# A change to a kernel

A Trainium2 kernel in raw Bass. Each change is traced through the code before it is run; then its result is given, and at the end why.

## The inputs

From the reference program:

~~~python
D_MODEL = 1024
BATCH = 1
SEQ = 256
DEPTH = 2
CHUNK = 64
Q_BLOCK = 128
NORM_EPS = 1e-6
RWKV_HEADS = 8
RWKV_HEAD_DIM = 64
RWKV_WIDTH = RWKV_HEADS * RWKV_HEAD_DIM
DECAY_LORA = 64
ICLR_LORA = 64
GATE_LORA = 128
DECAY_SCALE = math.exp(-0.5)
LNX_EPS = 64e-5
MLA_HEADS = 8
Q_LORA = 384
KV_LORA = 256
QK_NOPE = 64
QK_ROPE = 32
V_HEAD = 64
ROPE_THETA = 10000.0
D_FF = 2816
N_EXPERTS = 8
TOP_K = 2
D_FF_EXPERT = 3584
N_DENSE = (DEPTH + 1) // 2
N_MOE = DEPTH // 2
SHIFT_SIZES = (RWKV_WIDTH, RWKV_WIDTH, RWKV_WIDTH, DECAY_LORA, ICLR_LORA, GATE_LORA)
REST_SIZES = (Q_LORA, KV_LORA, QK_ROPE, D_MODEL, D_MODEL)
SHIFT_WIDTH = sum(SHIFT_SIZES)
IN_WIDTH = SHIFT_WIDTH + sum(REST_SIZES)
HEAD_DIM = 64
A_HEADS = 8
IDX_HEADS = 4
IDX_DIM = 64
TOPK_MAX = 256
B_HEADS = 4
B_VDIM = 2 * HEAD_DIM
D_A = A_HEADS * HEAD_DIM
D_B = B_HEADS * B_VDIM
FFN_HIDDEN = -(-8 * D_MODEL // (3 * 256)) * 256
EPS = 1e-6
DENSE_Q_BLOCK = 128
SPARSE_Q_BLOCK = 32
POS_OFFSET_MAX = 4096
def setup_inputs(seed=0):
    out = dict(first_inputs(seed))
    for name, value in second_inputs(seed + 1).items():
        if name != "x":
            out[name + "_2"] = value
    return out
def setup_inputs(seed=0):
    import zlib
    import numpy as np
    out = dict(_drawn_inputs(seed))
    spreads = {}
    factors = {'a0': 3.275,
     'k_k': 4.222,
     'lnx_g': 3.534,
     'lnx_b': 4.752,
     'q_norm': 7.506,
     'kv_norm': 3.501,
     'router_b': 3.096,
     'a_q_norm_2': 8.0,
     'a_k_norm_2': 8.0,
     'idx_k_norm_2': 3.684,
     'b_q_norm_2': 4.416,
     'b_k_norm_2': 4.991,
     'b_subln_2': 3.488}
    for name, (base, spread) in spreads.items():
        noise = np.random.default_rng([zlib.crc32(name.encode()), seed]).standard_normal(out[name].shape)
        drawn = base * np.exp(spread * noise) if base else spread * noise
        out[name] = __import__('jax').numpy.asarray(drawn.astype(out[name].dtype))
    for name, factor in factors.items():
        out[name] = (out[name] * factor).astype(out[name].dtype)
    return out
~~~

## The kernel

This version passes the check below. Parts that the changes do not touch are left out, as marked.

~~~python
import math
from contextlib import ExitStack
import numpy as np
import concourse.bass as bass
import concourse.mybir as mybir
F32 = mybir.dt.float32
I32 = mybir.dt.int32
ALU = mybir.AluOpType
ACT = mybir.ActivationFunctionType
AX = mybir.AxisListType
P = 128
T = 256
TT = T // P
D = 1024
KD = D // P
# ... lines 16 to 22 left out
SHIFT_M = 14
SHIFT_W = SHIFT_M * P
FF = 2816
FF_E = 3584
EXPERTS = 8
FW = 256
SLOTS = 6
NB = 4
MLA_SCALE = 96 ** -0.5
HEAD_SCALE = 64 ** -0.5
# ... lines 33 to 45 stand in the diff
V1 = {}
_at = 0
for _n, _w in [("ada_b0", 24), ("ada_b1", 24), ("norm_mix", 8), ("norm_ffn", 8), ("tshift_mu", 14), ("w0", 4),
# ... lines 49 to 66 left out
def constants():
    k = np.zeros((P, NCONST), np.float32)
    def put(name, a, rows=slice(0, P)):
        at, w = CONST[name]
        k[rows, at:at + w] = a
# ... lines 72 to 92 left out
    put("mla", np.where(kk // CHUNK <= q // CHUNK, 0, NEG))
    put("causal", np.where(kk <= q, 0, NEG))
    put("reset", (np.arange(T) % CHUNK != 0)[None, :])
    f = np.zeros((P, 2), np.float32)
    f32, f64 = np.float32(10000) ** (-np.arange(0, 32, 2, dtype=np.float32) / np.float32(32)), \
        np.float32(1) / np.float32(10000) ** (np.arange(0, 64, 2, dtype=np.float32) / np.float32(64))
# ... lines 99 to 104 stand in the diff
        self.n, self.pos, self.done, self.per = n, 0, [0] * n, 0
    def next(self):
        b = self.pos % self.n
        self.pos += 1
        k = self.done[b]
        self.done[b] += 1
        return b, k, self.per
    def start(self, per):
        self.pos = -(-self.pos // self.n) * self.n
        self.before, self.per = list(self.done), per
    def end(self, trips):
        assert all(d - b == self.per for d, b in zip(self.done, self.before))
        self.per = 0
        self.done = [b + trips * (d - b) for b, d in zip(self.before, self.done)]
def build(nc, A, out):
    ctx = ExitStack()
    with ctx:
        def sb(name, shape, dt=F32):
            return ctx.enter_context(nc.sbuf_tensor(name, shape, dt))
        def sem(name):
            return ctx.enter_context(nc.semaphore(name))
# ... lines 126 to 129 left out
        ones = sb("ones", [P, P])
# ... lines 131 to 134 left out
        sh = sb("sh", [P, SHIFT_M, T])
        qa = sb("qa", [P, 6, T])
        sg = sb("sg", [P, 16, T])
        state = sb("state", [P, RJ, 64])
        xrhs = sb("xrhs", [P, 512])
        mod = sb("mod", [P, 24])
        mod_next = sb("mod_next", [P, 24])
        gain = sb("gain", [P, 8])
        csil = sb("csil", [P, 8])
        small = sb("small", [P, 128])
        pc = sb("pc", [P, RJ, NCH])
# ... lines 146 to 151 stand in the diff
        ring_used = [sem(f"ring_used{i}") for i in range(SLOTS)]
# ... lines 153 to 162 stand in the diff
        h_ready = sem("h_ready")
        headscaled = sem("headscaled")
        kk_ready = sem("kk_ready")
# ... lines 166 to 177 left out
        router_exp = sem("router_exp")
# ... lines 179 to 195 left out
        sent, heard, used_banks = {}, {}, {}
        def one(name):
            sent[name] = sent.get(name, 0) + 1
            return 1
        def counts_of(who):
            reg, steps = [None], [0]
            def count(k, per):
                return k + reg[0] * per if per else k
            def next_of(name, per=1):
                k = heard[who, name] = heard.get((who, name), 0) + per
                return k
            def read_out(key):
                b, k, per = used_banks[key]
                return drained[b], count(k + 1, per)
            def full(key):
                b, k, per = used_banks[key]
                return filled[b], count(k + 1, per)
            def stepped():
                steps[0] += 1
                return steps[0]
            return reg, count, next_of, read_out, full, stepped
        def psum_of(key):
            return bank[used_banks[key][0]]
        def reader_of(key):
            return drained[used_banks[key][0]]
        W4 = w4[:, :]
        def slot4(i, n=1):
            return W4[:, i * 1024:(i + n) * 1024]
        def tiles(i, n):
            return W4[:, i * 1024:i * 1024 + n * T].rearrange("p (j t) -> p j t", t=T)
        def heads4(i):
            return slot4(i).rearrange("p (h t) -> p h t", t=P)
        def c(name, lo=0, hi=None):
            a, w = CONST[name]
            return con[:, a + lo:a + (w if hi is None else hi)]
        def over(ap, n):
            return ap.unsqueeze(1).to_broadcast([ap.shape[0], n, ap.shape[-1]])
        ident, blk = c("ident"), c("blk")
# ... lines 234 to 258 left out
        rs = tiles(2, 8)
        mrg1 = tiles(12, 8)
        qraw, qsin, qrot, krot = tiles(0, 8), tiles(2, 8), tiles(4, 8), tiles(6, 8)
        mvn = slot4(8).rearrange("p (a n) -> p a n", a=TT)
        sm1, pb1, pT1 = (slot4(i)[:, 0:768].rearrange("p (b n) -> p b n", b=2) for i in (9, 10, 11))
        oT1 = tiles(15, 4)
# ... lines 265 to 272 stand in the diff
        rl = W4[:, 12 * 1024:12 * 1024 + 1536].rearrange("p (h n) -> p h n", h=4)
        sc, wk, gt, eq = (W4[:, 14 * 1024 + i * 384:14 * 1024 + (i + 1) * 384] for i in range(4))
        selm = W4[:, 14 * 1024 + 1536:14 * 1024 + 1920]
        cs_ = W4[:, 13 * 1024 + 512:13 * 1024 + 896]
        sm2, pT2 = (slot4(i)[:, 0:768].rearrange("p (b n) -> p b n", b=2) for i in (16, 17))
        pb2 = W4[:, 0:1536].rearrange("p (b n) -> p b n", b=4)
# ... lines 279 to 285 stand in the diff
            if tag[0] == "A":
                return sm2, pb2, pT2, oA2, selm, HEAD_SCALE, 8, 1
            return sm2, pb2, pT2, oB2, c("causal"), HEAD_SCALE, 4, 2
        block = ctx.enter_context(nc.Block())
        @block.tensor
        def _(pe):
            reg, count, next_of, read_out, full, stepped = counts_of("pe")
            banks, slots = Turns(NB), Turns(SLOTS)
            release = []
            def mm(o, lhsT, rhs, start=True, stop=True, last=False, skip=False):
                ins = nc.tensor.matmul(o, lhsT, rhs, start=start, stop=stop, skip_group_check=skip)
                if release and not last:
                    ins.then_inc(ring_used[release.pop(0)], 1)
                return ins
            def take(key):
                b, k, per = used_banks[key] = banks.next()
                if k or per:
                    pe.wait_ge(drained[b], count(k, per))
                return bank[b], filled[b]
            def piece(kc, n=None):
                s, k, per = slots.next()
                n = n or 2048 // kc
                pe.wait_ge(ring_loaded[s], count(k + 1, per) * 16)
                return s, (lambda k0, lo, hi: ring[:, s, k0 * n + lo:k0 * n + hi])
            def contract(o, kt, lhs, rhs):
                for k in range(kt):
                    ins = mm(o, lhs(k), rhs(k), k == 0, k == kt - 1, last=k == kt - 1)
                return ins
            def sumsq(tag, groups):
                pe.wait_ge(squared, next_of("squared"))
                for g, js in enumerate(groups):
                    t, f = take(tag + (g,))
                    contract(t[:, 0:T], len(js), lambda k: ones[:, :], lambda k: sq[:, js[k], :]).then_inc(f, 1)
# ... lines 319 to 342 left out
            def attention(tag, q_of, k_of, v_of, rows):
# ... lines 344 to 350 left out
                for hd in range(n):
# ... lines 352 to 366 left out
                    mm(t[rows(hd), P:T], v_of(hd, 1), pT[:, hd % 2, T:T + P], False, True, last=True,
                       skip=True).then_inc(f, 1)
            def project(tag, kt, src):
                n = 2048 // kt
                for q in range(D // n):
                    s, w = piece(kt)
                    for m in range(n // P):
                        t, f = take(tag + (q * (n // P) + m,))
                        contract(t[:, 0:T], kt, lambda k: w(k, m * P, m * P + P), lambda k: src[:, k, :]).then_inc(f, 1)
                    release.append(s)
            def ffn_up(key):
                s1, w1 = piece(8)
                s3, w3 = piece(8)
# ... lines 380 to 387 left out
            def ffn_down(key, b):
                s2, w2 = piece(2)
                for k in range(2):
                    pe.wait_ge(*read_out(key + (k,)))
                    for m in range(KD):
                        ins = mm(accum[:, m, :], w2(k, m * P, m * P + P), hid[:, b, k, :], False, False,
                                 last=(k == 1 and m == KD - 1), skip=True)
                ins.then_inc(ring_used[s2], 1)
# ... lines 396 to 401 left out
            def ffn(key, trips, per, rest):
                for b in range(4):
                    mm(accum[:, 2 * b:2 * b + 2, :].rearrange("p m t -> p (m t)"), zeros[:, :], con[:, 0:512],
                       True, False, skip=True)
                assert not release
                slots.start(3 * per // SLOTS), banks.start(2 * per // NB)
                with pe.Fori(0, trips) as i:
                    reg[0] = i
                    ffn_steps(key + ("loop",), per)
                slots.end(trips), banks.end(trips)
# ... lines 412 to 417 stand in the diff
                t, f = take(("vec", v))
                nc.tensor.transpose(t[:, 0:P], vrow[:, v, :], ident).then_inc(f, 1)
            pe.wait_ge(x_in, next_of("x_in", 16))
            for k in range(0, KD, 2):
                t, f = take(("xT", k))
# ... lines 423 to 428 left out
            for l in range(2):
# ... lines 430 to 433 left out
                for i, (n, ms) in enumerate(B1_PIECES):
# ... lines 435 to 437 left out
                    for lo, M in ms:
                        t, f = take(("in", l, at))
                        contract(t[0:M, 0:T], KD, lambda k: w(k, lo, lo + M), lambda k: h[:, k, :]).then_inc(f, 1)
# ... lines 441 to 444 left out
                for name, r in (("w", slice(0, 64)), ("a", slice(64, 128))):
                    for j in range(RJ):
                        t, f = take((name, l, j))
                        mm(t[:, 0:T], up[r, 0, j * P:(j + 1) * P], sh[r, 12, :], last=True).then_inc(f, 1)
                pe.wait_ge(sig_g, next_of("sig_g"))
                for j in range(RJ):
                    t, f = take(("g", l, j))
                    mm(t[:, 0:T], up[:, 1, j * P:(j + 1) * P], sh[:, 13, :], last=True).then_inc(f, 1)
# ... lines 453 to 462 left out
                for a in range(TT):
                    ts = slice(a * P, (a + 1) * P)
# ... lines 465 to 541 left out
                for half in range(2):
# ... lines 543 to 545 left out
                    for i in range(4):
# ... lines 547 to 549 left out
                        if hd:
                            pe.wait_ge(*read_out(("q", l, hd - 1)))
                            t, f = take(("qrot", l, hd - 1))
                            mm(t[0:96, 0:T], c("rot96")[0:96, :], qraw[0:96, hd - 1, :], last=True).then_inc(f, 1)
# ... lines 554 to 556 left out
                mm(t[0:96, 0:T], c("rot96")[0:96, :], qraw[0:96, 7, :], last=True).then_inc(f, 1)
                s, w = piece(2)
                for i in range(8):
                    t, f = take(("kn_", l, i))
                    contract(t[0:64, 0:T], 2, lambda k: w(k, i * P, i * P + 64), lambda k: qa[:, 3 + k, :]).then_inc(f, 1)
# ... lines 562 to 567 left out
                mm(t[0:96, 0:T], c("rot96")[0:96, :], qa[0:96, 5, :], last=True).then_inc(f, 1)
# ... lines 569 to 575 left out
                pe.wait_ge(*read_out(("mla", l, "o", 7)))
# ... lines 577 to 581 left out
                if l == 0:
                    ffn(("ffn", 0), FF // FW // 4, 4, FF // FW % 4)
                else:
                    pe.wait_ge(router_in, next_of("router_in", 32))
                    for a in range(TT):
                        t, f = take(("logits", a))
# ... lines 588 to 601 stand in the diff
            t, f = take(("lam",))
            mm(t[:, 0:4], ones[0:64, :], small[0:64, 0:4], last=True).then_inc(f, 1)
            pe.wait_ge(x_ready, next_of("x_ready"))
            for l in range(2):
                sumsq(("m1", l), [range(KD)])
                nat, gate = 0, 0
                for i, (n, kind) in enumerate(B2_PIECES):
# ... lines 609 to 627 left out
                    else:
                        for m in range(2):
                            t, f = take(("gt", l, gate) if kind == "gate" else ("tr", l, kind + m))
                            gate += kind == "gate"
                            contract(t[:, 0:T], KD, lambda k: w(k, m * P, m * P + P), lambda k: h[:, k, :]).then_inc(f, 1)
# ... lines 633 to 673 left out
        def _(act):
            reg, count, next_of, read_out, full, stepped = counts_of("act")
            def fn(o, i, f, **kw):
                return nc.scalar.activation(o, i, f, **kw)
# ... lines 678 to 712 left out
            def gated_hidden(key, n):
                for i in range(n):
                    for m in range(2):
                        act.wait_ge(*full(key + (i, m)))
                        t = psum_of(key + (i, m))
                        fn(sil[:, (2 * i + m) % 4, :], t[:, 0:T], ACT.Silu).then_inc(silu_ready, 1)
            def ffn(key, trips, per, rest):
                with act.Fori(0, trips) as i:
                    reg[0] = i
                    gated_hidden(key + ("loop",), per)
                if rest:
                    gated_hidden(key + ("rest",), rest)
# ... lines 725 to 735 left out
            for l in range(2):
# ... lines 737 to 793 left out
                for ch in range(NCH):
                    for par in range(2):
# ... lines 796 to 798 left out
                        fn(yT[r, :, ch * 64:ch * 64 + 64], t[r, 0:T].rearrange("p (j t) -> p j t", t=64),
                                 ACT.Copy).then_inc(reader_of(("Y", l, ch, par)), 1)
# ... lines 801 to 805 left out
                fn(ysq[:, :, :], yT[:, :, :], ACT.Square).then_inc(squared, one("squared"))
# ... lines 807 to 825 left out
                if l == 0:
                    ffn(("ffn", 0), FF // FW // 4, 4, FF // FW % 4)
                else:
                    act.wait_ge(logits_ready, next_of("logits_ready"))
# ... lines 830 to 840 stand in the diff
            act.wait_ge(*full(("lam",)))
            nc.scalar.activation(small[:, 4:8], psum_of(("lam",))[:, 0:4], ACT.Exp
                                 ).then_inc(reader_of(("lam",)), 1)
# ... lines 844 to 903 left out
        def _(dve):
            reg, count, next_of, read_out, full, stepped = counts_of("dve")
            gates = Turns(1)
            V = nc.vector
            def tt(o, a, b, op):
                return V.tensor_tensor(o, a, b, op)
            def ts(o, a, s1, s2=None, op0=ALU.mult, op1=ALU.add):
                return V.tensor_scalar(o, a, s1, s2, op0, op1) if s2 is not None else V.tensor_scalar(o, a, s1, None, op0)
            def stt(o, a, s, b, op0, op1):
                return V.scalar_tensor_tensor(out=o, in0=a, scalar=s, in1=b, op0=op0, op1=op1)
            MUL, ADD, SUB = ALU.mult, ALU.add, ALU.subtract
# ... lines 915 to 950 left out
            def attention(tag, lam=None):
# ... lines 952 to 962 left out
                def normed(u):
# ... lines 964 to 969 left out
                    if comps == 2 and u % 2:
                        ts(r, r, lam).then_inc(dve_step, 1)
# ... lines 972 to 974 left out
                        stt(p0[:, P:3 * P], p[:, P:3 * P], r[:, 1:2], p0[:, P:3 * P], MUL, ADD).then_inc(probs, one("probs"))
# ... lines 976 to 988 left out
            def pick(s, m, k, gt_, eq_, cum_, st):
                ts(gt_, s, m, op0=ALU.is_gt).then_inc(dve_step, 1)
                dve.wait_ge(dve_step, stepped())
                ts(eq_, s, m, op0=ALU.is_equal).then_inc(dve_step, 1)
                dve.wait_ge(dve_step, stepped())
                V.tensor_reduce(small[:, st:st + 1], gt_, AX.X, ADD).then_inc(dve_step, 1)
                dve.wait_ge(dve_step, stepped())
                ts(small[:, st:st + 1], small[:, st:st + 1], -1.0, float(k)).then_inc(dve_step, 1)
                dve.wait_ge(dve_step, stepped())
                n = s.shape[-1]
                V.tensor_tensor_scan(cum_, c("reset")[:, 1:2].to_broadcast([P, n]), eq_, 0.0, MUL, ADD).then_inc(dve_step, 1)
                dve.wait_ge(dve_step, stepped())
                ts(cum_, cum_, small[:, st:st + 1], op0=ALU.is_le).then_inc(dve_step, 1)
                dve.wait_ge(dve_step, stepped())
                tt(eq_, eq_, cum_, MUL).then_inc(dve_step, 1)
# ... lines 1004 to 1010 stand in the diff
                        dve.wait_ge(*full(key + (i, m)))
# ... lines 1012 to 1033 stand in the diff
            for v in range(3):
                dve.wait_ge(*full(("vec", v)))
                t = psum_of(("vec", v))
                V.tensor_copy(pv[:, v, :], t[:, 0:P]).then_inc(reader_of(("vec", v)), 1)
            dve.wait_ge(pos_in, next_of("pos_in", 32))
            V.tensor_copy(pos_f[:, 0:2, :], pos_i[:, :, :]).then_inc(dve_step, 1)
            dve.wait_ge(dve_step, stepped())
            for b in range(2):
                for k, (add_turn, add_angle) in enumerate(((0.25, math.pi / 2), (0.0, 0.0))):
                    o = turn[:, 2 * b + k, :]
                    n_ = turns[:, 0, :]
                    ts(o, pos_f[:, b, :], c("freq")[:, b:b + 1]).then_inc(dve_step, 1)
                    dve.wait_ge(dve_step, stepped())
                    ts(n_, o, 1.0 / TWO_PI, add_turn).then_inc(dve_step, 1)
                    dve.wait_ge(dve_step, stepped())
                    ts(n_, n_, ROUND, op0=ADD).then_inc(dve_step, 1)
                    dve.wait_ge(dve_step, stepped())
                    ts(n_, n_, -ROUND, op0=ADD).then_inc(dve_step, 1)
                    dve.wait_ge(dve_step, stepped())
                    stt(o, n_, -TWO_PI_HI, o, MUL, ADD).then_inc(dve_step, 1)
                    dve.wait_ge(dve_step, stepped())
                    stt(o, n_, -(TWO_PI - TWO_PI_HI), o, MUL, ADD).then_inc(dve_step, 1)
                    dve.wait_ge(dve_step, stepped())
                    ts(o, o, add_angle, op0=ADD).then_inc(dve_step, 1)
                    dve.wait_ge(dve_step, stepped())
                    ts(o, o, 3.1415925, -3.1415925, ALU.min, ALU.max).then_inc(dve_step, 1)
                    dve.wait_ge(dve_step, stepped())
            ts(small[:, 126:127], turn[:, 0, 0:1], 1.0).then_inc(angles, one("angles"))
            for k in range(0, KD, 2):
                dve.wait_ge(*full(("xT", k)))
                t = psum_of(("xT", k))
                V.tensor_copy(x[:, k:k + 2, :], t[:, 0:512].rearrange("p (j t) -> p j t", t=T)).then_inc(reader_of(("xT", k)), 1)
            dve.wait_ge(*read_out(("xT", 6)))
            dve.wait_ge(sines, next_of("sines"))
            for l in range(2):
# ... lines 1069 to 1086 left out
                    ins = V.tensor_tensor_scan(cum[:, j, :], c("reset"), dec[:, j, :], 0.0, MUL, ADD)
# ... lines 1088 to 1226 left out
                V.tensor_copy(krot[pe_rows, :, :], kpe[pe_rows, 0:1, :].to_broadcast([32, 8, T])).then_inc(roped, one("roped"))
# ... lines 1228 to 1230 left out
                if l == 0:
                    dve.wait_ge(mod_full, next_of("mod_full"))
                    tt(mod_next[:, :], accum[:, 2, 0:24], col1(1, "ada_b0", 0, 24), ADD).then_inc(dve_step, 1)
                    dve.wait_ge(dve_step, stepped())
                for m in range(KD):
                    dve.wait_ge(*full(("yb", l, m)))
                    t = psum_of(("yb", l, m))
                    tt(tmp1[:, m % 4, :], t[:, 0:T], sg[:, 8 + m, :], MUL).then_inc(reader_of(("yb", l, m)), 1)
# ... lines 1239 to 1241 left out
                for m in range(KD):
                    dve.wait_ge(*full(("wo", l, m)))
                    t = psum_of(("wo", l, m))
                    stt(x[:, m, :], t[:, 0:T], mod[:, 16 + m:17 + m], x[:, m, :], MUL, ADD).then_inc(reader_of(("wo", l, m)), 1)
# ... lines 1246 to 1250 left out
                else:
                    for a in range(TT):
                        dve.wait_ge(*full(("logits", a)))
                        t = psum_of(("logits", a))
                        V.tensor_copy(router["lg"](a), t[:, 0:8]).then_inc(reader_of(("logits", a)), 1)
                        dve.wait_ge(*read_out(("logits", a)))
                        V.max(router["m8"](a), router["lg"](a)).then_inc(dve_step, 1)
                        dve.wait_ge(dve_step, stepped())
                        ins = ts(small[:, 24 + a:25 + a], router["m8"](a)[:, 0:1], -1.0)
                        if a == 0:
# ... lines 1261 to 1285 stand in the diff
            full_norm(("nf", 0), x, col1(0, "norm_final", 0, 8), None).then_inc(dve_step, 1)
            dve.wait_ge(dve_step, stepped())
            dl = [[col2(l, "diff_lambda", i)[0:64, :] for i in range(4)] for l in range(2)]
            for l in range(2):
                for i in range(2):
                    ins = tt(small[0:64, 2 * l + i:2 * l + i + 1], dl[l][2 * i], dl[l][2 * i + 1], MUL)
            ins.then_inc(lam_prod, one("lam_prod"))
            dve.wait_ge(*read_out(("lam",)))
            for l in range(2):
                tt(small[:, 8 + l:9 + l], small[:, 5 + 2 * l:6 + 2 * l], small[:, 4 + 2 * l:5 + 2 * l], SUB).then_inc(dve_step, 1)
                dve.wait_ge(dve_step, stepped())
                ts(small[:, 8 + l:9 + l], small[:, 8 + l:9 + l], -LAM_INIT[l], op0=ADD).then_inc(dve_step, 1)
                dve.wait_ge(dve_step, stepped())
            ts(small[:, 124:125], small[:, 8:9], 1.0).then_inc(x_ready, one("x_ready"))
            for l in range(2):
                full_norm(("m1", l, 0), h, col2(l, "attn_norm", 0, 8), None).then_inc(h_ready, one("h_ready"))
                for g, n in HN_GROUPS:
# ... lines 1303 to 1309 left out
                    dve.wait_ge(headscaled, sent["headscaled"])
# ... lines 1311 to 1328 left out
                for lo, hi, a in ((0, P, 0), (P, 3 * P, 1)):
# ... lines 1330 to 1339 left out
                    m8 = small[:, 48:56]
# ... lines 1341 to 1381 left out
        def _(sp_):
            reg, count, next_of, read_out, full, stepped = counts_of("sp")
            slots = Turns(SLOTS)
            def load(src, kc, n):
                s, k, per = slots.next()
                if k or per:
                    sp_.wait_ge(ring_used[s], k + reg[0] * per if per else k)
                sp_.dma_start(ring[:, s, 0:kc * n].rearrange("p (c n) -> p c n", c=kc), src).then_inc(ring_loaded[s], 16)
# ... lines 1390 to 1398 left out
            def ffn_pieces(n, w1, w3, w2, f0):
                def down(q):
                    load(w2(q)[bass.ds(f0(q), FW), :].rearrange("(c p) n -> p c n", p=P), 2, D)
                for q in range(n):
                    load(rows(w1(q))[:, :, bass.ds(f0(q), FW)], 8, FW)
                    load(rows(w3(q))[:, :, bass.ds(f0(q), FW)], 8, FW)
                    if q:
                        down(q - 1)
                down(n - 1)
            def ffn(w1, w3, w2, trips, per, rest):
                slots.start(3 * per // SLOTS)
                with sp_.Fori(0, trips) as i:
                    reg[0] = i
                    ffn_pieces(per, lambda q: w1, lambda q: w3, lambda q: w2, lambda q: i * (per * FW) + q * FW)
                slots.end(trips)
                if rest:
                    ffn_pieces(rest, lambda q: w1, lambda q: w3, lambda q: w2, lambda q: (trips * per + q) * FW)
            for l in range(2):
# ... lines 1417 to 1426 left out
                load(rows(A["w_kvb"][l]), 2, 1024)
                if l == 0:
                    modulation(1, 0)
                matrix(A["mla_out"][l], 4)
                matrix(A["w_o"][l], 8)
# ... lines 1432 to 1443 stand in the diff
                    load(rows(A["w_in_2"][l])[:, :, at:at + n], 8, n)
                    at += n
# ... lines 1446 to 1451 left out
        def _(pool):
            def vector_in(v, row, src, n=P, col=0):
                r = src.shape[0] if len(src.shape) == 2 else 1
                pool.dma_start(vrow[row:row + r, v, col:col + n],
                               src if len(src.shape) == 2 else src.unsqueeze(0)).then_inc(vectors_in, 16)
# ... lines 1457 to 1476 left out
            for l in range(2):
                if l:
                    b, k, _ = used_banks["g", 0, 3]
# ... lines 1480 to 1501 left out
    arrays, A = {}, {}
# ... lines 1503 to 1505 left out
        A[name] = nc.dram_tensor(f"in_{name}_dram", a.shape, _mybir.dt.from_np(a.dtype), kind="ExternalInput").ap()
# ... lines 1507 to 1510 left out
~~~

## The check

Each version is built for the chip and then run in the instruction-level simulator with its race detector on. The run must end, and the outputs must be finite and agree with the reference within bounds. A version can fail by a data race, a semaphore race, a deadlock, NaN or inf, wrong values, a read of memory that it has not written, or a refusal by the build. The simulator fills memory that was never written with NaN and refuses most reads of bytes that still belong to an earlier tile.

## Change 1, to the kernel above

~~~diff
--- before.py
+++ after.py
@@ -33,13 +33,22 @@
 K_SEL = 64
 NEG = -1.0e30
 GONE = -3.0e38
+RANK_TILES = [2, 2, 2, 1, 1, 1, 1, 1]
+JOBS = [(r, t) for r, n in enumerate(RANK_TILES) for t in range(n)]
+JOB_OF = {rt: j for j, rt in enumerate(JOBS)}
+NJ = len(JOBS)
+CHUNKS_E = FF_E // FW
+UNITS = [(r, i) for r in range(EXPERTS) for i in range(CHUNKS_E)]
+GATHER = [(0, 512), (512, 1024), (1024, NJ * P)]
+UNSEL = 1024.0
 TWO_PI = 2 * math.pi
 TWO_PI_HI = 6.28125
 ROUND = 1.5 * 2 ** 23
 CONST = {}
 _at = 0
 for _n, _w in [("ident", P), ("blk", P), ("strict", P), ("incl", P), ("lvl0t", P), ("lvl", 6 * P),
-               ("rot64", P), ("rot96", 96), ("mla", 384), ("causal", 384), ("reset", T), ("freq", 2)]:
+               ("rot64", P), ("rot96", 96), ("mla", 384), ("causal", 384), ("reset", T), ("freq", 2),
+               ("tri", P), ("iota", T), ("iota_p", 2), ("index", EXPERTS)]:
     CONST[_n] = (_at, _w)
     _at += _w
 NCONST = _at
@@ -99,6 +108,10 @@
     f[64:96, 0] = np.tile(f32, 2)
     f[:, 1] = np.tile(f64, 4)
     put("freq", f)
+    put("tri", i < j)
+    put("iota", np.arange(T)[None, :] + 0 * i)
+    put("iota_p", i + P * np.arange(2)[None, :])
+    put("index", np.arange(EXPERTS)[None, :] + 0 * i)
     return k
 class Turns:
     def __init__(self, n):
@@ -146,6 +159,7 @@
         iwt = sb("iwt", [P, TT, 4])
         up = sb("up", [P, 2, 512])
         rt = sb("rt", [P, 72])
+        rank_ids = sb("rank_ids", [P, EXPERTS], I32)
         bank = [ctx.enter_context(nc.psum_tensor(f"bank{i}", [P, 512], F32)) for i in range(NB)]
         accum = ctx.enter_context(nc.psum_tensor("accum", [P, KD, T], F32))
         ring_loaded = [sem(f"ring_loaded{i}") for i in range(SLOTS)]
@@ -153,10 +167,12 @@
         filled = [sem(f"filled{i}") for i in range(NB)]
         drained = [sem(f"drained{i}") for i in range(NB)]
         dve_step, act_step = sem("dve_step"), sem("act_step")
-        silu_ready, gate_half = sem("silu_ready"), sem("gate_half")
+        silu_ready = sem("silu_ready")
         acc_full = sem("acc_full")
         angles = sem("angles")
-        combined = sem("combined")
+        selected, ids_ready, grouped, weighted = sem("selected"), sem("ids_ready"), sem("grouped"), sem("weighted")
+        cw_copied = sem("cw_copied")
+        y_full, y_drained = sem("y_full"), sem("y_drained")
         consts_in = sem("consts_in")
         cum_ready = sem("cum_ready")
         exps = sem("exps")
@@ -265,8 +281,27 @@
         tmp1 = tiles(16, 4)
         kpe = tiles(17, 4)
         hid = tiles(0, 4).rearrange("p (b m) t -> p b m t", b=2)
-        sil, half3 = tiles(1, 4), tiles(2, 4)
-        cb = tiles(4, 8)
+        sil = tiles(1, 4)
+        hgT = W4[:, 0:KD * NJ * P].rearrange("p (k s) -> p k s", k=KD)
+        y_at = KD * NJ * P
+        h_nat = W4[:, y_at + 4096:y_at + 6144].rearrange("p (a n) -> p a n", a=TT)
+        pick_in = W4[:, y_at + 6144:y_at + 6144 + TT * NJ * P].rearrange("p (a s) -> p a s", a=TT)
+        pick_out = sh[:, 0:NJ, :]
+        sil_e, hid_e, hidT = sg[:, 8:12, :], sg[:, 12:16, :], qa[:, 0:4, :]
+        rk = up[:, 0, :]
+        oneh, rtmp8 = (rk[:, i:i + 64].rearrange("p (r e) -> p r e", e=EXPERTS) for i in (128, 192))
+        def y_of(j):
+            if j < 9:
+                return W4[:, y_at + j * 1024:y_at + (j + 1) * 1024]
+            return sg[:, 4 * (j - 9):4 * (j - 9) + 4, :].rearrange("p j t -> p (j t)")
+        def y_bank(r, t):
+            return t if RANK_TILES[r] == 2 else r % 2
+        def y_acc(r, t):
+            b = y_bank(r, t)
+            return accum[:, 4 * b:4 * b + 4, :].rearrange("p j t -> p (j t)")
+        def y_before(r):
+            mine = {y_bank(r, t) for t in range(RANK_TILES[r])}
+            return max([j + 1 for j, (q, t) in enumerate(JOBS) if q < r and y_bank(q, t) in mine], default=0)
         qk, qkr = tiles(0, 20), tiles(5, 20)
         avn, bvn = (slot4(i).rearrange("p (a n) -> p a n", a=TT) for i in (10, 11))
         rs2, rtmp = tiles(12, 4), tiles(13, 4)
@@ -279,7 +314,10 @@
         oA2, oB2 = tiles(18, 4), tiles(19, 4)
         mrg2, tmp2 = tiles(12, 8), tiles(14, 4)
         router = dict(lg=lambda a: small[:, 32 + 8 * a:40 + 8 * a], m8=lambda a: small[:, 48 + 8 * a:56 + 8 * a],
-                      e=lambda a: small[:, 64 + 8 * a:72 + 8 * a], comb=lambda a: small[:, 104 + 8 * a:112 + 8 * a])
+                      e=lambda a: small[:, 64 + 8 * a:72 + 8 * a], comb=lambda a: small[:, 104 + 8 * a:112 + 8 * a],
+                      sel=lambda a: rk[:, 8 * a:8 * a + 8], pos=lambda a: rk[:, 16 + 8 * a:24 + 8 * a],
+                      posr=lambda a: rk[:, 48 + 8 * a:56 + 8 * a], cwr=lambda a: rk[:, 64 + 8 * a:72 + 8 * a],
+                      unsel=rk[:, 96:112], key=rk[:, 32:40], rank=rk[:, 40:48], ids=rk[:, 80:88])
         def attention_plan(tag):
             if tag[0] == "mla":
                 return sm1, pb1, pT1, oT1, c("mla"), MLA_SCALE, 8, 1
@@ -412,6 +450,96 @@
                 if rest:
                     ffn_steps(key + ("rest",), rest)
                 mm(accum[:, 7, :], zeros[:, :], con[:, 0:T], False, True, last=True, skip=True).then_inc(acc_full, one("acc_full"))
+            def expert_up(r, i):
+                ts = [take(("gu", r, i, t)) for t in range(RANK_TILES[r])]
+                s1, w1 = piece(8)
+                for t, (b, _) in enumerate(ts):
+                    j = JOB_OF[r, t]
+                    for k in range(KD):
+                        ins = mm(b[:, 0:FW], hgT[:, k, j * P:(j + 1) * P], w1(k, 0, FW), k == 0, k == KD - 1)
+                release.append(s1)
+                s3, w3 = piece(8)
+                for t, (b, f) in enumerate(ts):
+                    j = JOB_OF[r, t]
+                    for k in range(KD):
+                        ins = mm(b[:, FW:2 * FW], hgT[:, k, j * P:(j + 1) * P], w3(k, 0, FW), k == 0, k == KD - 1,
+                                 last=k == KD - 1)
+                    ins.then_inc(f, 1)
+                release.append(s3)
+            def expert_turn(r, i):
+                for t in range(RANK_TILES[r]):
+                    pe.wait_ge(*read_out(("gu", r, i, t)))
+                    b, f = take(("ht", r, i, t))
+                    for m in range(2):
+                        ins = nc.tensor.transpose(b[:, m * P:(m + 1) * P],
+                                                  hid_e[:, 2 * (i % 2) + t, m * P:(m + 1) * P], ident)
+                    ins.then_inc(f, 1)
+            def expert_down(r, i):
+                if i == 0 and y_before(r):
+                    pe.wait_ge(y_drained, y_before(r))
+                s2, w2 = piece(2)
+                for t in range(RANK_TILES[r]):
+                    pe.wait_ge(*read_out(("ht", r, i, t)))
+                    for k in range(2):
+                        for n in range(2):
+                            ins = mm(y_acc(r, t)[:, n * 512:(n + 1) * 512],
+                                     hidT[:, 2 * (i % 2) + t, k * P:(k + 1) * P], w2(k, n * 512, (n + 1) * 512),
+                                     i == 0 and k == 0, i == CHUNKS_E - 1 and k == 1, last=k == 1 and n == 1, skip=True)
+                    if i == CHUNKS_E - 1:
+                        ins.then_inc(y_full, one("y_full"))
+                release.append(s2)
+            def combine(m, js):
+                for j in js:
+                    ins = mm(accum[:, m, :], y_of(j)[:, m * P:(m + 1) * P], pick_out[:, j, :], j == 0, j == NJ - 1,
+                             last=j == NJ - 1, skip=True)
+                return ins
+            def experts():
+                for a in range(TT):
+                    for g in range(2):
+                        t, f = take(("hnat", a, g))
+                        for i in range(4):
+                            ins = nc.tensor.transpose(t[:, i * P:(i + 1) * P], h[:, g * 4 + i, a * P:(a + 1) * P], ident)
+                        ins.then_inc(f, 1)
+                pe.wait_ge(selected, next_of("selected"))
+                t, f = take(("pos",))
+                mm(t[:, 0:8], c("tri"), router["sel"](0), last=True)
+                mm(t[:, 8:16], c("tri"), router["sel"](1), True, False, last=True)
+                mm(t[:, 8:16], ones[:, :], router["sel"](0), False, True, last=True)
+                mm(t[:, 16:24], ones[:, :], router["sel"](0), True, False, last=True)
+                mm(t[:, 16:24], ones[:, :], router["sel"](1), False, True, last=True).then_inc(f, 1)
+                pe.wait_ge(*read_out(("hnat", 1, 1)))
+                pe.wait_ge(grouped, next_of("grouped"))
+                for lo, hi in GATHER:
+                    for k in range(KD):
+                        t, f = take(("gather", lo, k))
+                        contract(t[:, 0:hi - lo], TT, lambda a: h_nat[:, a, k * P:(k + 1) * P],
+                                 lambda a: pick_in[:, a, lo:hi]).then_inc(f, 1)
+                pe.wait_ge(weighted, next_of("weighted"))
+                for r in range(EXPERTS):
+                    t, f = take(("row", r))
+                    for n, name in enumerate(("posr", "cwr")):
+                        for a in range(TT):
+                            ins = mm(t[:, n * T + a * P:n * T + (a + 1) * P],
+                                     router[name](a)[:, r:r + 1].to_broadcast([P, P]), ident, last=True)
+                    ins.then_inc(f, 1)
+                pe.wait_ge(*read_out(("gather", GATHER[-1][0], KD - 2)))
+                pe.wait_ge(*read_out(("gather", GATHER[-1][0], KD - 1)))
+                for n, (r, i) in enumerate(UNITS):
+                    expert_up(r, i)
+                    if n:
+                        expert_down(*UNITS[n - 1])
+                    expert_turn(r, i)
+                pe.wait_ge(y_drained, NJ - 1)
+                pe.wait_ge(*read_out(("row", EXPERTS - 1)))
+                combine(0, range(NJ - 1))
+                expert_down(*UNITS[-1])
+                pe.wait_ge(y_drained, NJ)
+                for m in range(KD):
+                    if m:
+                        combine(m, range(NJ - 1))
+                    ins = combine(m, [NJ - 1])
+                    if m % 2:
+                        ins.then_inc(acc_full, one("acc_full"))
             pe.wait_ge(consts_in, next_of("consts_in", 16))
             pe.wait_ge(vectors_in, next_of("vectors_in", 16 * N_VEC))
             for v in range(3):
@@ -588,14 +716,7 @@
                         for k in range(KD):
                             mm(t[:, 0:8], h[:, k, a * P:(a + 1) * P], rt[:, k * 8:k * 8 + 8], k == 0, False, last=True)
                         mm(t[:, 0:8], ones[0:1, :], rt[0:1, 64:72], False, True, last=True).then_inc(f, 1)
-                    pe.wait_ge(combined, next_of("combined"))
-                    for e in range(EXPERTS):
-                        t, f = take(("comb", e))
-                        for a in range(TT):
-                            ins = mm(t[:, a * P:(a + 1) * P], router["comb"](a)[:, e:e + 1].to_broadcast([P, P]),
-                                     ident, last=True)
-                        ins.then_inc(f, 1)
-                    ffn(("ffn", 1), FF_E // FW, EXPERTS, 0)
+                    experts()
                 pe.wait_ge(x_ready, next_of("x_ready"))
             sumsq(("nf",), [range(KD)])
             pe.wait_ge(lam_prod, next_of("lam_prod"))
@@ -830,11 +951,28 @@
                     for a in range(TT):
                         ins = fn(router["e"](a), router["lg"](a), ACT.Exp, bias=small[:, 24 + a:25 + a])
                     ins.then_inc(router_exp, one("router_exp"))
-                    for e in range(EXPERTS):
-                        act.wait_ge(*full(("comb", e)))
-                        nc.scalar.activation(cb[:, e, :], psum_of(("comb", e))[:, 0:T], ACT.Copy
-                                             ).then_inc(reader_of(("comb", e)), 1)
-                    ffn(("ffn", 1), FF_E // FW, EXPERTS, 0)
+                    for a in range(TT):
+                        for g in range(2):
+                            act.wait_ge(*full(("hnat", a, g)))
+                            fn(h_nat[:, a, g * 512:(g + 1) * 512], psum_of(("hnat", a, g))[:, 0:512], ACT.Copy
+                               ).then_inc(reader_of(("hnat", a, g)), 1)
+                    for lo, hi in GATHER:
+                        for k in range(0, KD, 2):
+                            act.wait_ge(*full(("gather", lo, k)))
+                            fn(hgT[:, k, lo:hi], psum_of(("gather", lo, k))[:, 0:hi - lo], ACT.Copy
+                               ).then_inc(reader_of(("gather", lo, k)), 1)
+                    for r in range(EXPERTS):
+                        act.wait_ge(*full(("row", r)))
+                        fn(hid_e[:, r % 4, :], psum_of(("row", r))[:, T:2 * T], ACT.Copy).then_inc(cw_copied, one("cw_copied"))
+                    for n, (r, i) in enumerate(UNITS):
+                        for t in range(RANK_TILES[r]):
+                            act.wait_ge(*full(("gu", r, i, t)))
+                            fn(sil_e[:, 2 * (i % 2) + t, :], psum_of(("gu", r, i, t))[:, 0:FW], ACT.Silu
+                               ).then_inc(silu_ready, 1)
+                        for t in range(RANK_TILES[r]):
+                            act.wait_ge(*full(("ht", r, i, t)))
+                            fn(hidT[:, 2 * (i % 2) + t, :], psum_of(("ht", r, i, t))[:, 0:FW], ACT.Copy
+                               ).then_inc(reader_of(("ht", r, i, t)), 1)
                 act.wait_ge(x_ready, next_of("x_ready"))
             squares(x[:, :, :], 8)
             root([("nf", 0)], rs[:, 0:1, :])
@@ -1004,7 +1142,7 @@
                 dve.wait_ge(dve_step, stepped())
                 tt(gt_, gt_, eq_, ADD).then_inc(dve_step, 1)
                 dve.wait_ge(dve_step, stepped())
-            def gated_hidden(key, n, combined):
+            def gated_hidden(key, n):
                 for i in range(n):
                     for m in range(2):
                         b = (2 * i + m) % 4
@@ -1012,22 +1150,80 @@
                         t = psum_of(key + (i, m))
                         _, k, per = gates.next()
                         dve.wait_ge(silu_ready, count(k + 1, per))
-                        if combined:
-                            tt(half3[:, b, :], t[:, T:2 * T], cb[:, i, :], MUL).then_inc(gate_half, 1)
-                            dve.wait_ge(gate_half, count(k - gate0[0] + 1, per))
-                        src = half3[:, b, :] if combined else t[:, T:2 * T]
-                        tt(hid[:, i % 2, m, :], src, sil[:, b, :], MUL).then_inc(reader_of(key + (i, m)), 1)
-            def ffn(key, trips, per, rest, combined=False):
-                gate0[0] = gates.done[0]
+                        tt(hid[:, i % 2, m, :], t[:, T:2 * T], sil[:, b, :], MUL).then_inc(reader_of(key + (i, m)), 1)
+            def ffn(key, trips, per, rest):
                 gates.start(2 * per)
                 with dve.Fori(0, trips) as i:
                     reg[0] = i
-                    gated_hidden(key + ("loop",), per, combined)
+                    gated_hidden(key + ("loop",), per)
                 gates.end(trips)
                 if rest:
-                    gated_hidden(key + ("rest",), rest, combined)
+                    gated_hidden(key + ("rest",), rest)
                 dve.wait_ge(acc_full, next_of("acc_full"))
-            gate0 = [0]
+            def drain_y(r):
+                for t in range(RANK_TILES[r]):
+                    dve.wait_ge(y_full, next_of("y_full"))
+                    V.tensor_copy(y_of(JOB_OF[r, t]), y_acc(r, t)).then_inc(y_drained, one("y_drained"))
+            def by_rank(dst, values):
+                tt(rtmp8, oneh, values.unsqueeze(1).to_broadcast([P, EXPERTS, EXPERTS]), MUL).then_inc(dve_step, 1)
+                dve.wait_ge(dve_step, stepped())
+                V.tensor_reduce(dst, rtmp8, AX.X, ADD).then_inc(dve_step, 1)
+                dve.wait_ge(dve_step, stepped())
+            def route():
+                square = [P, EXPERTS, EXPERTS]
+                for a in range(TT):
+                    pick(router["lg"](a), router["m8"](a)[:, 1:2], 2, router["sel"](a), small[:, 88:96], small[:, 96:104], 28)
+                ts(router["unsel"], rk[:, 0:16], -UNSEL, UNSEL, MUL, ADD).then_inc(selected, one("selected"))
+                dve.wait_ge(selected, sent["selected"])
+                dve.wait_ge(*full(("pos",)))
+                t = psum_of(("pos",))
+                tt(rk[:, 16:32], t[:, 0:16], router["unsel"], ADD).then_inc(dve_step, 1)
+                dve.wait_ge(dve_step, stepped())
+                stt(router["key"], t[:, 16:24], float(EXPERTS), c("index"), MUL, SUB).then_inc(reader_of(("pos",)), 1)
+                dve.wait_ge(*read_out(("pos",)))
+                key, index = router["key"], c("index")
+                tt(rtmp8, key.unsqueeze(1).to_broadcast(square), key.unsqueeze(2).to_broadcast(square), ALU.is_gt
+                   ).then_inc(dve_step, 1)
+                dve.wait_ge(dve_step, stepped())
+                V.tensor_reduce(router["rank"], rtmp8, AX.X, ADD).then_inc(dve_step, 1)
+                dve.wait_ge(dve_step, stepped())
+                tt(oneh, router["rank"].unsqueeze(1).to_broadcast(square), index.unsqueeze(2).to_broadcast(square),
+                   ALU.is_equal).then_inc(dve_step, 1)
+                dve.wait_ge(dve_step, stepped())
+                by_rank(router["ids"], index)
+                V.tensor_copy(rank_ids[:, :], router["ids"]).then_inc(ids_ready, one("ids_ready"))
+                for a in range(TT):
+                    by_rank(router["posr"](a), router["pos"](a))
+                for j, (r, t) in enumerate(JOBS):
+                    for a in range(TT):
+                        ins = ts(pick_in[:, a, j * P:(j + 1) * P], c("iota", t * P, (t + 1) * P),
+                                 router["posr"](a)[:, r:r + 1], op0=ALU.is_equal)
+                ins.then_inc(grouped, one("grouped"))
+                dve.wait_ge(router_exp, next_of("router_exp"))
+                for a in range(TT):
+                    tt(router["e"](a), router["e"](a), router["sel"](a), MUL).then_inc(dve_step, 1)
+                    dve.wait_ge(dve_step, stepped())
+                    V.tensor_reduce(small[:, 29:30], router["e"](a), AX.X, ADD).then_inc(dve_step, 1)
+                    dve.wait_ge(dve_step, stepped())
+                    V.reciprocal(small[:, 29:30], small[:, 29:30]).then_inc(dve_step, 1)
+                    dve.wait_ge(dve_step, stepped())
+                    ts(router["comb"](a), router["e"](a), small[:, 29:30]).then_inc(dve_step, 1)
+                    dve.wait_ge(dve_step, stepped())
+                    by_rank(router["cwr"](a), router["comb"](a))
+                ts(small[:, 30:31], small[:, 29:30], 1.0).then_inc(weighted, one("weighted"))
+                for lo, hi in GATHER:
+                    for k in range(1, KD, 2):
+                        dve.wait_ge(*full(("gather", lo, k)))
+                        V.tensor_copy(hgT[:, k, lo:hi], psum_of(("gather", lo, k))[:, 0:hi - lo]
+                                      ).then_inc(reader_of(("gather", lo, k)), 1)
+                for r in range(EXPERTS):
+                    dve.wait_ge(*full(("row", r)))
+                    dve.wait_ge(cw_copied, next_of("cw_copied"))
+                    b = psum_of(("row", r))
+                    for t in range(RANK_TILES[r]):
+                        ins = stt(pick_out[:, JOB_OF[r, t], :], b[:, 0:T], c("iota_p", t, t + 1), hid_e[:, r % 4, :],
+                                  ALU.is_equal, MUL)
+                    ins.then_inc(reader_of(("row", r)), 1)
             V.memset(ones[:, :], 1.0)
             V.memset(zeros[:, :], 0.0)
             V.memset(vrow[:, :, :], 0.0).then_inc(vectors_zeroed, one("vectors_zeroed"))
@@ -1261,25 +1457,20 @@
                             ins.then_inc(dve_step, 1)
                             dve.wait_ge(dve_step, stepped())
                     ins.then_inc(logits_ready, one("logits_ready"))
-                    dve.wait_ge(router_exp, next_of("router_exp"))
-                    for a in range(TT):
-                        s = slice(80, 88)
-                        pick(router["lg"](a), router["m8"](a)[:, 1:2], 2, small[:, 80:88], small[:, 88:96],
-                             small[:, 96:104], 28)
-                        tt(router["e"](a), router["e"](a), small[:, s], MUL).then_inc(dve_step, 1)
-                        dve.wait_ge(dve_step, stepped())
-                        V.tensor_reduce(small[:, 29:30], router["e"](a), AX.X, ADD).then_inc(dve_step, 1)
-                        dve.wait_ge(dve_step, stepped())
-                        V.reciprocal(small[:, 29:30], small[:, 29:30]).then_inc(dve_step, 1)
-                        dve.wait_ge(dve_step, stepped())
-                        ins = ts(router["comb"](a), router["e"](a), small[:, 29:30])
-                        if a == 0:
-                            ins.then_inc(dve_step, 1)
-                            dve.wait_ge(dve_step, stepped())
-                    ins.then_inc(combined, one("combined"))
-                    dve.wait_ge(*read_out(("comb", 7)))
-                    ffn(("ffn", 1), FF_E // FW, EXPERTS, 0, combined=True)
+                    route()
+                    for n, (r, i) in enumerate(UNITS):
+                        for t in range(RANK_TILES[r]):
+                            dve.wait_ge(*full(("gu", r, i, t)))
+                            _, k, per = gates.next()
+                            dve.wait_ge(silu_ready, count(k + 1, per))
+                            tt(hid_e[:, 2 * (i % 2) + t, :], psum_of(("gu", r, i, t))[:, FW:2 * FW],
+                               sil_e[:, 2 * (i % 2) + t, :], MUL).then_inc(reader_of(("gu", r, i, t)), 1)
+                        if i == 0 and r:
+                            drain_y(r - 1)
+                    drain_y(EXPERTS - 1)
                 for m in range(KD):
+                    if l and m % 2 == 0:
+                        dve.wait_ge(acc_full, next_of("acc_full"))
                     ins = stt(x[:, m, :], accum[:, m, :], mod[:, 16 + m:17 + m], x[:, m, :], MUL, ADD)
                 ins.then_inc(x_ready, one("x_ready"))
                 dve.wait_ge(x_ready, sent["x_ready"])
@@ -1432,12 +1623,20 @@
                 if l == 0:
                     ffn(A["ffn_w1"][0], A["ffn_w3"][0], A["ffn_w2"][0], FF // FW // 4, 4, FF // FW % 4)
                 else:
-                    slots.start(3 * EXPERTS // SLOTS)
-                    with sp_.Fori(0, FF_E // FW) as i:
-                        reg[0] = i
-                        ffn_pieces(EXPERTS, lambda e: A["moe_w1"][0, e], lambda e: A["moe_w3"][0, e],
-                                   lambda e: A["moe_w2"][0, e], lambda e: i * FW)
-                    slots.end(FF_E // FW)
+                    sp_.wait_ge(ids_ready, next_of("ids_ready"))
+                    expert = {}
+                    def expert_down(r, i):
+                        load(A["moe_w2"][0, bass.ds(expert[r], 1), i * FW:(i + 1) * FW, :].rearrange(
+                            "o (c p) n -> p (o c) n", p=P), 2, D)
+                    for n, (r, i) in enumerate(UNITS):
+                        if i == 0:
+                            expert[r] = sp_.value_load(rank_ids[0:1, r:r + 1], min_val=0, max_val=EXPERTS - 1)
+                        for w in ("moe_w1", "moe_w3"):
+                            load(A[w][0, bass.ds(expert[r], 1), :, i * FW:(i + 1) * FW].rearrange(
+                                "o (c p) n -> p (o c) n", p=P), 8, FW)
+                        if n:
+                            expert_down(*UNITS[n - 1])
+                    expert_down(*UNITS[-1])
             for l in range(2):
                 at = 0
                 for n, kind in B2_PIECES:
~~~

### Trace

1. Hunks in order.
 - Constants: RANK_TILES, JOBS (NJ = 6+5 = 11), UNITS (8·14 = 112), GATHER; `con` gains tri, iota, iota_p, index (394 columns).
 - `rank_ids` in SBUF (32 B); semaphores swapped.
 - Views: `hgT`, `h_nat`, `pick_in`, `y_of` on W4; `pick_out` on `sh`; `sil_e`/`hid_e` on `sg`; `hidT` on `qa`; `rk` on `up`.
 - PE: `experts()` replaces the expert loop. ACT: copies and Silu. DVE: `route()`, gating, drains, four `acc_full` waits. SP: weight loads at a register-held expert.

2. Capacity. Can a rank hold more tokens than its tiles? There are 512 assignments in all. An expert at rank 3 has three others at least as large, so it holds at most 512/4 = 128, one tile. Ranks 0 to 2 hold at most 256, two tiles. No token is dropped for any routing.

3. Ranking. `stt(router["key"], t[:, 16:24], float(EXPERTS), c("index"), MUL, SUB)` gives 8·count − e, so keys are distinct. `rtmp8[e', e]` = key[e] > key[e'], and the sum over the last axis is a permutation 0..7. `oneh[r, e]` = rank[e] == r, so `by_rank` picks the right column. Unselected tokens get position ≥ 1024, which matches no slot in 0..255.

4. The "pos" bank. The Trainium skill's PSUM page says a starting matmul clears written-bits over its whole bank. Does that damage the sums? Columns 0:8 are finished before 8:16 starts. The start=False matmul on 8:16 follows directly, and 16:24 starts only afterwards. Cleared bits leave data in place, so all three results survive.

5. `rk` layout: sel 0:16, pos 16:32, key 32:40, rank 40:48, posr 48:64, cwr 64:80, ids 80:88, unsel 96:112, oneh 128:192, rtmp8 192:256. These are disjoint and inside 512 columns. Layer 1's use of `up` is the "w", "a" and "g" matmuls, long before. `pick` scratch (small 88:104, 28) misses lg, m8, e and comb, so ACT's concurrent Exp into 64:80 meets no DVE access until `dve.wait_ge(router_exp, ...)`.

6. W4 ranges in floats. `hgT` is 0..11264; `y_at` = 11264; `h_nat` 15360..17408; `pick_in` 17408..20224; `y_of(8)` ends at 20480, the end of slot 19, which `oB2` already names. `y_of(4)` to `y_of(8)` overlay `h_nat` and `pick_in`. Could a drain overwrite them while the gather reads? Job 4 is drained at rank 2, after the PE has passed every gather matmul. Jobs 9 and 10 go to sg[0:4] and sg[4:8], apart from sil_e and hid_e.

7. hnat and gather. Four hnat tiles use all four banks, each drained once by ACT. PE waits `read_out(("hnat", 1, 1))`, the last ACT copy; ACT is a strict FIFO by the skill's TensorE page, and its increments are attached to the copies. `grouped` covers `pick_in`. Gather k even goes to ACT and k odd to DVE, in different banks. Before the units the PE waits on both KD−2 and KD−1, so both engines' last `hgT` writes are covered. DVE reaches its odd copies only after `weighted`, which needs `router_exp`; ACT issues that before hnat, so there is no cycle.

8. Row tiles. ACT reads columns T:2T, then `cw_copied`; DVE waits for it before reading the same bank, so no two readers collide. ACT's write of `hid_e[r % 4]` for row 4 needs that row full. Its bank is row 0's, so `take` waited for DVE's increment after reading hid_e[0]. `pick_out[p, token]` = (pos == p + 128t)·weight, as intended.

9. Unit trips. (0,0): gu takes two banks; w1 runs into 0:256 and w3 into 256:512, and the second start only clears the bits of finished columns. Silu comes first, then DVE after `silu_ready`. Gates continue from layer 0's 22 uses, so the first wait is 23. Turn takes two more banks. A middle trip (3,5) takes one and one. sil_e, hid_e and hidT alternate by i%2; 14 chunks per rank is even, so parity keeps alternating across ranks. Reuse at n+2 lies behind the PE's turn n+1, which waited for DVE's gu n+1, and behind the in-order down n.

10. Accumulators. y_bank for ranks 3..7 is 1,0,1,0,1. `y_before` gives 0,2,4,6,5,7,8,9. At r = 4 the value 5 means job 4, bank 0's last user, is drained. Deadlock? `expert_down(r-1, 13)` raises `y_full` before `expert_turn(r, 0)`. DVE does gu(r,0), then `drain_y(r-1)`; PE waits for it no earlier than in `expert_down(r, 0)`, one unit later. While DVE drains tile 0, the PE writes tile 1's other two banks.

11. Ending. `pe.wait_ge(y_drained, NJ - 1)` = 10 releases bank pair 0 (job 9). `combine(0, range(10))` writes accum[0], while the last down writes accum[4:8]. After 11, `combine(0, [10])` adds onto set bits. Only then does m = 1 start and clear the shared bank, with m = 0 finished. `acc_full` rises at m = 1, 3, 5, 7: four rises against DVE's four waits, each covering a whole PSUM bank.

12. Ring. PE pieces run w1, w3, then the previous unit's w2; SP loads in the same order, the final w2 last. Is every slot released once? s1 rides on the first w3 matmul, s3 on the next down, s2 on the next up or combine. Matmuls carrying another increment are marked last. Neither side calls `slots.start`, and both continue at per = 0.

13. SP operands. `ids_ready` follows the int copy into `rank_ids`, so value_load reads written bytes. expert[r−1] is still held for the trailing down. The load shapes [128, 8, 256] and [128, 2, 1024] match `ring[:, s, 0:kc*n]`. `(o c)` merges a size-1 axis; for w2 that axis's stride is not c's span, so it rests on the builder treating size 1 as free, which is not shown.

14. Legality. Each DVE instruction has at most one PSUM tensor. Chained DVE operations wait on `dve_step`, answering the skill's warning about stale same-engine reads. The definitions of `i` and `j` behind `tri` and `iota`, and the total SBUF use, are left out; growth is about 1.6 KB.

15. Weighing. No ordering or value fault was found. The riskiest new access is the bank-sharing combine into accum beside the final down, closed by `pe.wait_ge(y_drained, NJ - 1)` and then `NJ`. The remaining doubt is a build refusal at the dynamic rearranged loads. The forecast is a pass.

Verdict before the run: it passes the check (chance of passing: 82 in 100).

### Result

The version passed the check. It also gave the right result on a Trainium2 chip.

## Why change 1 passed

A near version failed with a data race:

~~~text
PsumBankConflict: PSUM bank conflict (core 0): DVE READ(accum) and the earlier PE WRITE(accum) both use PSUM bank 4, partitions 0-31, and nothing orders them: the earlier instruction is PE instruction #7052 and engine DVE is only synchronized with PE instructions through #7042.
Prior Instruction I-8758 :  PE Matmult out=[dt.float32@accum_set+256:[[2048, 128], [1, 256]]] in=[dt.float32@sh_set+2304:[[3584, 128], [1, 256]], dt.float32@sg_set+128:[[4096, 128], [1, 128]]] start_tensor_calc=False stop_tensor_calc=False tile_size=(128, 128) tile_position=(0, 0) 
[cut]
~~~

From that version to this one:

~~~diff
--- before.py
+++ after.py
@@ -538,5 +538,7 @@
                     if m:
                         combine(m, range(NJ - 1))
-                    combine(m, [NJ - 1]).then_inc(acc_full, one("acc_full"))
+                    ins = combine(m, [NJ - 1])
+                    if m % 2:
+                        ins.then_inc(acc_full, one("acc_full"))
             pe.wait_ge(consts_in, next_of("consts_in", 16))
             pe.wait_ge(vectors_in, next_of("vectors_in", 16 * N_VEC))
@@ -1468,5 +1470,5 @@
                     drain_y(EXPERTS - 1)
                 for m in range(KD):
-                    if l:
+                    if l and m % 2 == 0:
                         dve.wait_ge(acc_full, next_of("acc_full"))
                     ins = stt(x[:, m, :], accum[:, m, :], mod[:, 16 + m:17 + m], x[:, m, :], MUL, ADD)
~~~

The easiest break is the end of the expert layer. `accum` holds 256 fp32 per `m`, so two values of `m` share one 2 KiB PSUM bank. DVE evacuates `accum[:, m, :]` while PE still combines later columns. Here `if m % 2:` raises `acc_full` only after both halves of a bank are written, and DVE waits under `if l and m % 2 == 0:`. Four increments meet four waits, each releasing one whole bank.

The near version attached `acc_full` to every `combine(m, [NJ - 1])` and waited before every `m`. After the first increment DVE could read `accum` at m = 0 while PE wrote m = 1 in that bank. The message fits. PE's output is `accum_set+256`, which is m = 1; `sh_set+2304` is 9·256, so job 9; `sg_set+128` is job 9's second 128-column block. DVE was synchronized only through #7042, and the write is #7052. The reading line is likely the `stt` into `x`.

The deciding rule is the skill's PSUM page and the message together: a bank, not an address, must be ordered between engines. Inside PE, `combine(0, [NJ - 1])` finishes before m = 1 starts and clears that bank's bits.

The trace in hindsight. The forecast was right; step 11 decided it, by pairing the four `acc_full` rises with whole banks. Step 6 is false in "Job 4 is drained at rank 2": job 4 belongs to rank 2, and `drain_y(r - 1)` copies it in unit (3, 0); the ordering conclusion stands. Step 12 is false for unit (0, 0) in "s3 on the next down": no down comes between that up and the next one, so its s3 rides on unit (0, 1)'s first w1 matmul; each slot is still released once. Steps 13 and 14 rested on unprinted builder behaviour, left-out definitions and the SBUF total; the result settles that the loads build, the space fits and the values agree.

To carry over. When a change lets one engine evacuate a PSUM tensor piece by piece while TensorE still writes it, check how many pieces share a 2 KiB bank and that each signal follows the last write to that bank.
